# A change to a kernel

A Trainium2 kernel in Tile. Each change is traced through the code before it is run; then its result is given, and at the end why.

## The inputs

From the reference program:

~~~python
D_MODEL = 1024
BATCH = 1
SEQ = 512
DEPTH = 1
PLE_DIM = 256
D_FF = 2816
N_HEADS = 8
N_KV_HEADS = 2
HEAD_DIM = 64
HEADS_PER_GROUP = N_HEADS // N_KV_HEADS
NSA_WIDTH = N_HEADS * HEAD_DIM
KV_WIDTH = N_KV_HEADS * HEAD_DIM
S5_WIDTH = D_MODEL - NSA_WIDTH
S5_GROUP = 16
S5_GROUPS = S5_WIDTH // S5_GROUP
S5_STATE = 64
CMP_LEN = 32
CMP_STRIDE = 16
CMP_HIDDEN = 256
SEL_BLOCK = 64
SEL_TOPK = 16
WINDOW = 512
Q_BLOCK = 128
ROPE_THETA = 10000.0
RMS_EPS = 1e-6
NEG = -1e30
BIG = 1e9
IN_COLS = NSA_WIDTH + 6 * KV_WIDTH + 3 * N_HEADS + S5_WIDTH
kernel_name = "hybrid_nsa_s5_macaron_block"
~~~

The reference program's inputs, by name, type and shape:

~~~text
x: float32 [1, 512, 1024]
p: float32 [1, 1, 512, 256]
norm_ffn1: float32 [1, 1024]
ffn1_w1: float32 [1, 1024, 2816]
ffn1_w3: float32 [1, 1024, 2816]
ffn1_w2: float32 [1, 2816, 1024]
norm_mix: float32 [1, 1024]
w_in: float32 [1, 1024, 1816]
cmp_pe_k: float32 [1, 32, 64]
cmp_pe_v: float32 [1, 32, 64]
cmp_wk1: float32 [1, 2048, 256]
cmp_wk2: float32 [1, 256, 64]
cmp_wv1: float32 [1, 2048, 256]
cmp_wv2: float32 [1, 256, 64]
s5_a_re: float32 [1, 32, 64]
s5_a_im: float32 [1, 32, 64]
s5_log_dt: float32 [1, 32]
s5_b_re: float32 [1, 32, 64, 16]
s5_b_im: float32 [1, 32, 64, 16]
s5_c_re: float32 [1, 32, 16, 64]
s5_c_im: float32 [1, 32, 16, 64]
s5_d: float32 [1, 32, 16]
s5_w_glu: float32 [1, 512, 512]
s5_b_glu: float32 [1, 512]
w_out: float32 [1, 1024, 1024]
norm_ffn2: float32 [1, 1024]
ffn2_w1: float32 [1, 1024, 2816]
ffn2_w3: float32 [1, 1024, 2816]
ffn2_w2: float32 [1, 2816, 1024]
norm_ple: float32 [1, 1024]
w_ple_gate: float32 [1, 1024, 1024]
w_ple: float32 [1, 256, 1024]
norm_final: float32 [1024]
~~~

## The kernel

This version passes the check below. Parts that the changes do not touch are left out, as marked.

~~~python
import math
from contextlib import ExitStack
import numpy as np
import concourse.bass as bass
import concourse.tile as tile
from concourse import mybir
from concourse._compat import with_exitstack
F32 = mybir.dt.float32
FR = mybir.dt.float32r
BF = mybir.dt.bfloat16
I32 = mybir.dt.int32
AF = mybir.ActivationFunctionType
OP = mybir.AluOpType
AX = mybir.AxisListType
D_MODEL = 1024
SEQ = 512
PLE_DIM = 256
D_FF = 2816
KT = D_MODEL // 128
FT_N = D_FF // 128
CHUNKS = [range(0, 6), range(6, 12), range(12, 17), range(17, 22)]
UNIT = 1024
NEG = -1e30
MAGIC = 12582912.0
LOG2E = 1.4426950408889634
NG = 32
GC = 4
NCH = NG // GC
def _ffn_order():
    order = []
    for c, fl in enumerate(CHUNKS):
        order.append(("up", fl[0]))
        if c:
            order.append(("down", c - 1))
        order.extend(("up", f) for f in fl[1:])
    order.append(("down", len(CHUNKS) - 1))
    return order
FFN_ORDER = _ffn_order()
def _unit_widths():
    w = []
    def ffn():
        for kind, i in FFN_ORDER:
            w.extend([UNIT, UNIT] if kind == "up" else [UNIT] * len(CHUNKS[i]))
# ... lines 44 to 53 left out
UNIT_W = _unit_widths()
UNIT_OFF = np.concatenate([[0], np.cumsum(UNIT_W)]).tolist()
@with_exitstack
def block_kernel(ctx: ExitStack, tc: tile.TileContext, a: dict, out: bass.AP):
    nc = tc.nc
    V, S, G, PE = nc.vector, nc.scalar, nc.gpsimd, nc.tensor
    PS = bass.MemoryType.PSUM
    pers = ctx.enter_context(tc.tile_pool(name="pers", bufs=1))
    ring = ctx.enter_context(tc.tile_pool(name="ring", bufs=1))
    psum = ctx.enter_context(tc.tile_pool(name="psum", bufs=2, space=PS))
    dram = ctx.enter_context(tc.tile_pool(name="dram", bufs=1, space=bass.MemoryType.DRAM))
    def bank(tag, shape=(128, 512), dt=F32):
        return psum.tile(list(shape), dt, tag=tag, name="ps_" + tag)
    h = pers.tile([128, KT, SEQ], F32, name="h")
    xv = a["xT"].rearrange("(k p) t -> p k t", p=128)
    gains = pers.tile([128, 4, KT], F32, name="gains")
    nc.scalar.dma_start(gains, a["gains"])
    raws, loads = {}, {}
    def load_unit(i, q):
        w = UNIT_W[i]
        raw = ring.tile([128, UNIT], F32, tag="raw", name="raw", bufs=4)
        src = a["wpack"][128 * UNIT_OFF[i]:128 * UNIT_OFF[i + 1]].rearrange("(p c) -> p c", c=w)
        loads[i] = q.dma_start(raw[:, :w], src)
        raws[i] = raw
# ... lines 78 to 84 left out
    ident = pers.tile([128, 128], F32, name="ident")
    nc.gpsimd.dma_start(ident, a["ident"])
    identb = pers.tile([128, 128], BF, name="identb")
    G.tensor_copy(identb, ident)
    ones = pers.tile([128, 128], F32, name="ones")
    G.memset(ones, 1.0)
    def mm(o, lhsT, rhs, start, stop, **kw):
        PE.matmul(o, lhsT, rhs, start=start, stop=stop, **kw)
    unit_i = [0]
    def unit(raw_only=False, keep=None, sub=None):
        i = unit_i[0]
        unit_i[0] += 1
        w = UNIT_W[i]
        if i not in raws:
            load_unit(i, nc.scalar)
        raw = raws.pop(i)
        if raw_only:
            return raw
        pool, n = (keep, 5) if keep else (ring, 3)
        hi = pool.tile([128, UNIT], FR, tag="hi", name="hi", bufs=n)
        lo = pool.tile([128, UNIT], FR, tag="lo", name="lo", bufs=n)
        for c in ((slice(0, 512), slice(512, w)) if i == 0 else (slice(0, w),)):
            S.copy(hi[:, c], raw[:, c])
            (sub or V).tensor_tensor(lo[:, c], raw[:, c], hi[:, c].bitcast(F32), OP.subtract)
        return hi, lo
    def mm3(o, wh, wl, xh, xl, first, last):
        mm(o, wh, xh, first, False)
        mm(o, wh, xl, False, False)
        mm(o, wl, xh, False, last)
    xpool = ctx.enter_context(tc.tile_pool(name="xpool", bufs=1))
    npool = ctx.enter_context(tc.tile_pool(name="npool", bufs=1))
    class Norm:
        def __init__(self, gi, split=True):
            self.gi = gi
            self.split = split
            if split:
                self.xh = xpool.tile([128, KT, SEQ], FR, tag="xh", name="xh")
                self.xl = xpool.tile([128, KT, SEQ], FR, tag="xl", name="xl")
            self.acc = npool.tile([128, SEQ], F32, tag="acc", name="acc", bufs=1)
        def split_k(self, k):
            g = gains[:, self.gi, k:k + 1]
            S.activation(self.xh[:, k, :], h[:, k, :], AF.Copy, scale=g)
            V.scalar_tensor_tensor(self.xl[:, k, :], h[:, k, :], g, self.xh[:, k, :].bitcast(F32),
                                   OP.mult, OP.subtract)
        def square(self, k, adder):
            if k == 0:
                S.activation(self.acc, h[:, k, :], AF.Square)
            else:
                sq = npool.tile([128, SEQ], F32, tag="sq", name="sq", bufs=1)
                S.activation(sq, h[:, k, :], AF.Square)
                adder.tensor_tensor(self.acc, self.acc, sq, OP.add)
        def feed(self, k):
            if self.split:
                self.split_k(k)
            self.square(k, V)
        def finish(self):
            self.ri, pb = rsqrt_rows([self.acc], 4)
            self.rb = npool.tile([128, SEQ], F32, tag="rb", name="rb", bufs=1)
            V.tensor_copy(self.rb, pb)
    def rsqrt_rows(parts, nb):
# ... lines 145 to 148 left out
        ms, ri, t = (npool.tile([128, 4], F32, tag=n, name=n, bufs=2)[:, :nb] for n in ("ms", "ri", "nt"))
# ... lines 150 to 154 left out
        dg = npool.tile([128, 4, 128], F32, tag="dg", name="dg")[:, :nb]
# ... lines 156 to 160 left out
    def dump_h():
        for k in range(KT):
            nc.sync.dma_start(out.rearrange("(k p) t -> p k t", p=128)[:, k, :], h[:, k, :])
    negh = pers.tile([128, 4], F32, name="negh")
    G.memset(negh, -0.5)
    def ffn(nrm, done, bg=None, first=None):
        wait = next(bg) if bg else None
        with tc.tile_pool(name="ffn", bufs=2, reuse_waits="tile") as fp:
            hid = {}
            def up(f):
# ... lines 171 to 179 left out
                t1 = fp.tile([128, SEQ], F32, tag="t1", name="t1")
                V.tensor_tensor(t1, z[0], nrm.rb, OP.mult)
                S.activation(t1, t1, AF.Silu)
                t3 = fp.tile([128, SEQ], F32, tag="t3", name="t3")
                V.tensor_tensor(t3, z[1], nrm.rb, OP.mult)
                V.tensor_tensor(t3, t1, t3, OP.mult)
                hh = fp.tile([128, SEQ], FR, tag="hh", name="hh", bufs=8)
                hl = fp.tile([128, SEQ], FR, tag="hl", name="hl", bufs=8)
# ... lines 188 to 204 left out
            for kind, i in FFN_ORDER:
                if kind == "up":
                    up(i)
                    for _ in range(2):
                        if wait is not None and i >= wait:
                            wait = next(bg, None)
                else:
                    down(CHUNKS[i], i == len(CHUNKS) - 1)
    s5d = dram.tile([128, NG, 512], F32, tag="s5d", name="s5d")
    fd, md, gd, cd, sd = (s5d[:, :, i:j] for i, j in ((0, 128), (128, 256), (256, 384), (384, 448), (448, 512)))
    r8 = pers.tile([128, NG], F32, name="r8")
    def s5_constants(sp):
        yield 3
        if True:
            def t32(name, n=1):
                return sp.tile([128, n, NG], F32, name=name) if n > 1 else sp.tile([128, NG], F32, name=name)
            def late(dst, src):
                with tc.issue_after(loads[7].ins):
                    nc.scalar.dma_start(dst, src)
            prm = t32("prm", 3)
            late(prm, a["s5_prm"])
            bx = sp.tile([128, 2, NG, 16], F32, tag="bx", name="bx")
            late(bx, a["s5_b"])
            cx = sp.tile([128, 2, NG, 16], F32, name="cx")
            late(cx, a["s5_c"])
            dk = sp.tile([16, NG], F32, name="dk")
            late(dk, a["s5_dT"])
            sgn = sp.tile([128, 2], F32, name="sgn")
# ... lines 233 to 235 left out
            def exp(dst, src, w):
                xc, kk, f, p = (sp.tile([128, w], F32, tag=f"ex{i}", name=f"ex{i}") for i in range(4))
                ii = sp.tile([128, w], I32, tag="exi", name="exi")
# ... lines 239 to 250 left out
            PI = (3.140625, 9.67502593994140625e-4, 1.50995798977e-7)
            def reduce_pi(x, k, ph, mult):
                V.tensor_scalar(k, ph, 1.0 / (mult * math.pi), MAGIC, OP.mult, OP.add)
                V.tensor_scalar(k, k, -MAGIC, None, OP.add)
                src = ph
                for c in PI:
                    V.scalar_tensor_tensor(x, k, -c * mult, src, OP.mult, OP.add)
                    src = x
# ... lines 259 to 268 left out
            J = 9
# ... lines 270 to 329 left out
            b2 = sp.tile([128, 2, NG, 16], F32, name="b2")
            bt = sp.tile([128, NG, 16], F32, tag="bt", name="bt")
            def bc(t):
                return t[:, :, None].to_broadcast([128, NG, 16])
# ... lines 334 to 342 left out
            ft = sp.tile([128, NG, 8, 16], F32, tag="big0", name="ft")
# ... lines 344 to 349 left out
            fs = sp.tile([128, NG, 128], F32, tag="big1", name="fs")
# ... lines 351 to 358 left out
            gt = sp.tile([128, NG, 9, 16], F32, tag="big0", name="gt")
            cp = sp.tile([128, NG, 16], F32, name="cp")
            ct = sp.tile([128, NG, 16], F32, tag="bt", name="ct")
# ... lines 362 to 368 left out
            kt = sp.tile([16, NG, 128], F32, tag="big1", name="kt")
# ... lines 370 to 378 left out
            dd = sp.tile([16, NG, 16], F32, name="dd")
# ... lines 380 to 382 left out
            zz = sp.tile([128, NG, 112], F32, tag="big0", name="zz")
# ... lines 384 to 389 left out
            tcs = sp.tile([128, 2, NG, 64], F32, tag="big1", name="tcs")
            tc_, ts_ = tcs[:, 0], tcs[:, 1]
            w1 = sp.tile([128, NG, 32], F32, tag="bx", name="w1")
# ... lines 393 to 410 left out
    state = {}
    def feed_next(gi, split=True):
        def done(m):
            if m == 0:
                state["n"] = Norm(gi, split)
            state["n"].feed(m)
        return done
# ... lines 418 to 423 left out
    with tc.tile_pool(name="s5c", bufs=1, reuse_waits="tile") as sp:
# ... lines 425 to 432 left out
    ud = dram.tile([512, 8, 64], F32, tag="ud", name="ud")
    qd = dram.tile([64, 8, SEQ], F32, tag="qd", name="qd")
    kd = dram.tile([64, 4, SEQ], F32, tag="kd", name="kd")
    kcd = dram.tile([64, 2, SEQ], F32, tag="kcd", name="kcd")
    vcd = dram.tile([2, 64, SEQ], F32, tag="vcd", name="vcd")
    def mixer(ctx):
        mp = ctx.enter_context(tc.tile_pool(name="mix", bufs=1, reuse_waits="tile"))
        maskq = mp.tile([128, 128], BF, name="maskq")
        maskk = mp.tile([128, 128], BF, name="maskk")
        cmq = mp.tile([128, 4, 32], BF, name="cmq")
        cmk = mp.tile([32, SEQ], BF, name="cmk")
        for dst, n in ((maskq, "maskq"), (maskk, "maskk"), (cmq, "cmaskq"), (cmk, "cmaskk")):
            G.dma_start(dst, a[n])
        sel = mp.tile([48, 8], F32, name="sel")
        nc.scalar.dma_start(sel, a["sel"])
        orow = mp.tile([48, 3], F32, name="orow")
        nc.scalar.dma_start(orow, a["orow"])
        pe = mp.tile([128, 2, 16], F32, name="pe")
        nc.scalar.dma_start(pe, a["pe"])
        w2 = mp.tile([128, 2, 2, 64], F32, name="w2")
        nc.scalar.dma_start(w2, a["cmp_w2"])
        bglu = mp.tile([128, 4], F32, name="bglu")
        nc.scalar.dma_start(bglu, a["b_glu"])
        KA = mp.tile([128, 4, SEQ], FR, name="KA")
        KB = mp.tile([128, 4, SEQ], FR, name="KB")
        KAc = mp.tile([128, 2, 32], FR, name="KAc")
        KBc = mp.tile([128, 2, 32], FR, name="KBc")
        VL = mp.tile([128, 4, 4, 128], FR, name="VL")
        VLc = mp.tile([32, 2, 128], FR, name="VLc")
        gp1 = mp.tile([128, 4, 24], F32, name="gp1")
# ... lines 463 to 465 left out
        zero = mp.tile([128, 64], F32, name="zero")
        G.memset(zero, 0.0)
        tp = ctx.enter_context(tc.tile_pool(name="tmp", bufs=1, reuse_waits="tile"))
        s5x = ExitStack()
        s5w = s5x.enter_context(tc.tile_pool(name="s5w", bufs=2, reuse_waits="tile"))
# ... lines 471 to 474 left out
        def proj(tag="A"):
            wu = unit(sub=G)
            o = bank(tag)
            for k in range(KT):
                sl = slice(k * 128, (k + 1) * 128)
                mm3(o, wu[0][:, sl], wu[1][:, sl], nm.xh[:, k, :], nm.xl[:, k, :], k == 0, k == KT - 1)
            return o
        run = {"before": [], "now": []}
        def act(*args, **kw):
            with ExitStack() as order:
                for ins in run["before"]:
                    order.enter_context(tc.issue_after(ins.ins))
                run["now"].append(S.activation(*args, **kw))
        def new_run(table=None):
            run["before"], run["now"] = run["now"][-8:], []
            if table:
                run["before"] = [tc.keep_in_program_order(S.preload_act_table_set(table))]
        def s5_input():
            for m in range(4):
                o = proj("AD"[m % 2])
                ut = mp.tile([128, 8, 64], F32, tag="ut", name="ut", bufs=2)
# ... lines 496 to 498 left out
                if m % 2:
                    hf = m // 2
                    for s_ in range(8):
                        nc.sync.dma_start(u8[16 * s_:16 * s_ + 16, 16 * hf:16 * hf + 16],
                                          ud[256 * hf:256 * hf + 256, s_].rearrange("(g i) c -> i g c", i=16))
                yield
        cosr = mp.tile([128, SEQ], F32, name="cosr")
        sinr = mp.tile([128, SEQ], F32, name="sinr")
        ropes = []
        for i in range(2):
            raw = tp.tile([128, SEQ], F32, tag=f"r{i + 1}", name="rope")
            nc.gpsimd.dma_start(raw, a["rope"][:, i])
            ropes.append(raw)
        u8 = s5w.tile([128, NG, 64], F32, tag="u8", name="u8", bufs=1)
        def s5_in(j):
            sc = s5w.tile([128, GC, 512], F32, tag="sc", name="sc", bufs=3)
            G.dma_start(sc, s5d[:, GC * j:GC * j + GC])
            co, si = sc[:, :, 384:448], sc[:, :, 448:512]
            w = bank("D", (128, GC, 64))
            for g in range(GC):
                mm(w[:, g], sc[:, g, 0:128], u8[:, GC * j + g], True, True)
            t1, t2 = (s5w.tile([128, GC, 64], F32, tag=n, name=n) for n in ("t1", "t2"))
            V.tensor_tensor(t1, w, co, OP.mult)
# ... lines 522 to 524 left out
            vv = s5w.tile([128, GC, 64], F32, tag="vv", name="vv")
            for g in range(GC):
                V.tensor_tensor_scan(vv[:, g], r8[:, GC * j + g:GC * j + g + 1].to_broadcast([128, 64]), t1[:, g],
                                     0.0, OP.mult, OP.add)
            x1, x2 = (s5w.tile([128, GC, 64], F32, tag=n, name=n) for n in ("t1", "t2"))
            G.tensor_tensor(x2[64:128], vv[0:64], si[0:64], OP.mult)
            G.tensor_tensor(x2[0:64], vv[64:128], si[64:128], OP.mult)
            V.tensor_tensor(x1, vv, co, OP.mult)
            xx = s5w.tile([128, GC, 64], F32, tag="xx", name="xx")
            G.memset(xx[:, :, 0:1], 0.0)
            V.tensor_tensor(xx[:, :, 1:64], x1[:, :, 0:63], x2[:, :, 0:63], OP.add)
            return sc, xx
        def s5_out(j, yc, sc, xx):
            y = bank("D", (64, GC, 128))
            for g in range(GC):
                mm(y[:, g], u8[:, GC * j + g], sc[:, g, 128:256], True, False)
                mm(y[:, g], xx[:, g], sc[:, g, 256:384], False, True)
            half = slice(64 * (j % 2), 64 * (j % 2) + 64)
            S.copy(yc[:, :, half].rearrange("c t (g o) -> c g t o", o=16), y.rearrange("c g (t o) -> c g t o", o=16))
        def s5_back(m, yc):
            p = bank("D", (128, 8, 64))
            for t in range(8):
                PE.transpose(p[:, t], yc[:, t], ident[:64, :64])
            if m < 2:
                yt = mp.tile([128, SEQ], F32, tag="ut", name="yt", bufs=2)
            else:
                yt = npool.tile([128, SEQ], F32, tag=("sq", "dg")[m - 2], name="yt", bufs=1)
            S.copy(yt, p.rearrange("p t c -> p (t c)"))
            yts.append(yt)
        yts = []
        def s5_all():
            pend = s5_in(0)
            yield
            for j in range(NCH):
                nxt = s5_in(j + 1) if j + 1 < NCH else None
                yield
                if j % 2 == 0:
                    ysb = s5w.tile([64, 8, 128], F32, tag="ysb", name="ysb", bufs=1)
# ... lines 563 to 567 left out
        def rotary(dst, tag):
            oa = proj(tag)
            if not hasattr(nm, "rb"):
                nm.finish()
                for t, raw in zip((cosr, sinr), ropes):
                    V.tensor_tensor(t, raw, nm.rb, OP.mult)
            yield
            ob = proj(tag)
            a1, b1, a2, b2 = (tp.tile([128, SEQ], F32, tag=n, name=n) for n in ("r1", "rb1", "r2", "r3"))
            V.tensor_tensor(a1, oa, cosr, OP.mult)
            V.tensor_tensor(a2, oa, sinr, OP.mult)
            V.tensor_tensor(b1, ob, sinr, OP.mult)
            V.tensor_tensor(b2, ob, cosr, OP.mult)
            V.tensor_tensor(a1, a1, b1, OP.subtract)
            V.tensor_tensor(a2, a2, b2, OP.add)
            nc.sync.dma_start(dst[0:32].rearrange("r h t -> h r t"), a1)
            nc.sync.dma_start(dst[32:64].rearrange("r h t -> h r t"), a2)
            yield
        def kq():
            yield from rotary(kd, "A")
            for b in range(4):
                kf = mp.tile([128, SEQ], F32, tag="ra", name="kf", bufs=2)
                nc.sync.dma_start(kf[0:64], kd[:, b])
                nc.sync.dma_start(kf[64:128], kd[:, b])
                S.copy(KA[:, b], kf)
                V.tensor_tensor(KB[0:64, b], kf[0:64], KA[0:64, b].bitcast(F32), OP.subtract)
            yield from rotary(qd[:, 0:4], "B")
        def cmp_kv():
            o = proj()
            ta = mp.tile([128, SEQ], F32, tag="ra", name="ra", bufs=2)
            tb = tp.tile([128, SEQ], F32, tag="rb1", name="rb1")
            V.tensor_tensor(ta, o, cosr, OP.mult)
            V.tensor_tensor(tb[0:64], o[64:128], sinr[64:128], OP.mult)
            V.tensor_tensor(tb[64:128], o[0:64], sinr[0:64], OP.mult)
            V.tensor_tensor(ta[0:64], ta[0:64], tb[0:64], OP.subtract)
            V.tensor_tensor(ta[64:128], ta[64:128], tb[64:128], OP.add)
            for half in range(2):
                nc.sync.dma_start(kcd[32 * half:32 * half + 32].rearrange("r g t -> g r t"),
                                  ta[64 * half:64 * half + 64])
            yield
            o = proj()
            ta = mp.tile([128, SEQ], F32, tag="ra", name="ra", bufs=2)
            V.tensor_tensor(ta, o, nm.rb, OP.mult)
            nc.sync.dma_start(vcd.rearrange("g d t -> (g d) t"), ta)
            yield
        def v_gates():
            wv = [unit(sub=G) for _ in range(3)]
            for b in range(4):
                o = bank("A")
                ov = o[:, :280]
                for k in range(KT):
                    wt = wv[k // 3]
                    sl = slice((k % 3) * 280, (k % 3) * 280 + 280)
                    xs = slice(b * 128, (b + 1) * 128)
                    mm(ov, nm.xh[:, k, xs], wt[0][:, sl], k == 0, False)
                    mm(ov, nm.xh[:, k, xs], wt[1][:, sl], False, False)
                    mm(ov, nm.xl[:, k, xs], wt[0][:, sl], False, k == KT - 1)
                r1 = nm.ri[:, b:b + 1]
                pv = o[:, 0:256].rearrange("p (r d) -> p r d", r=4)
                S.activation(VL[:, b, :, 0:64], pv, AF.Copy, scale=r1)
                V.scalar_tensor_tensor(VL[:, b, :, 64:128], pv, r1, VL[:, b, :, 0:64].bitcast(F32),
                                       OP.mult, OP.subtract)
                V.tensor_scalar(gp1[:, b], o[:, 256:280], r1, -1.0, OP.mult, OP.mult)
                yield
            act(gp1, gp1, AF.Exp)
            V.tensor_scalar(gp1, gp1, 5e35, 1.0, OP.min, OP.add)
        def compress(src, i, pss):
            ev = []
            for g in range(2):
                st = tp.tile([128, SEQ], F32, tag=f"r{g + 1}", name="cst")
                nc.sync.dma_start(st[0:64], src[:, g])
                nc.sync.dma_start(st[64:128, 0:SEQ - 1], src[:, g, 1:SEQ])
                ev.append(st.rearrange("p (j l r) -> p l j r", l=8, r=2)[:, :, :, 0])
            sp = []
            for half in range(2):
                t = tp.tile([128, SEQ], F32, tag=("rb1", "r3")[half], name="cs")
                t = t.rearrange("p (l g j) -> p l g j", l=8, g=2)
                for g in range(2):
                    G.tensor_tensor(t[:, :, g], ev[g],
                                    pe[:, i, 8 * half:8 * half + 8, None].to_broadcast([128, 8, 32]), OP.add)
                sp.append(t)
            ps = bank("D", (63, 256))
            for q in range(4):
                raw = unit(True)
                for lq in range(4):
                    l = 4 * q + lq
                    lo = l // 8
                    xs = sp[lo][:, l % 8].rearrange("p g j -> p (g j)")[:, lo:lo + 63]
                    mm(ps, xs, raw[:, lq * 256:lq * 256 + 256], l == 0, l == 15)
                yield
            pss.append(ps)
        def cmp_all():
            hkv = npool.tile([128, SEQ], F32, tag="acc", name="chid", bufs=1)[:, :252]
            hk, hv = hkv.rearrange("p (i m c) -> i p m c", i=2, m=2)[0], hkv.rearrange("p (i m c) -> i p m c", i=2, m=2)[1]
            pss = []
            yield from compress(kcd, 0, pss)
            yield from compress(vcd.rearrange("g d t -> d g t"), 1, pss)
            for ps, hid in zip(pss, (hk, hv)):
                ht = mp.tile([128, SEQ], F32, tag="ra", name="ht", bufs=2)[:63, :256]
                act(ht, ps, AF.Gelu_apprx_tanh)
                pt = bank("C", (128, 2, 63))
                for m in range(2):
                    PE.transpose(pt[:, m], ht[:, m * 128:m * 128 + 128], ident[:63, :63])
                S.copy(hid, pt)
            p = bank("D", (64, 2, 32))
            for m in range(2):
                mm(p.rearrange("p g j -> p (g j)")[:, 0:63], w2[:, 0, m], hk[:, m], m == 0, m == 1)
            p = p[:, :, 0:31]
            S.copy(KAc[0:64, :, 0:31], p)
            S.copy(KAc[64:128, :, 0:31], p)
            V.tensor_tensor(KBc[0:64, :, 0:31], p, KAc[0:64, :, 0:31].bitcast(F32), OP.subtract)
            for g in range(2):
                p = bank("D", (31, 64))
                for m in range(2):
                    mm(p, hv[:, m, 32 * g:32 * g + 31], w2[:, 1, m], m == 0, m == 1)
                S.copy(VLc[0:31, g, 0:64], p)
                V.tensor_tensor(VLc[0:31, g, 64:128], p, VLc[0:31, g, 0:64].bitcast(F32), OP.subtract)
        def glu():
            for m in range(4):
                yt = yts[m]
                act(yt, yt, AF.Gelu_apprx_tanh)
                S.copy(oh[:, m], yt)
                V.tensor_tensor(ol[:, m], yt, oh[:, m].bitcast(F32), OP.subtract)
            yield
            for m in range(4):
                if m % 2 == 0:
                    wu = unit(sub=G)
                o = bank("A")
                for k in range(4):
                    q = (m * 4 + k) % 8
                    sl = slice(q * 128, (q + 1) * 128)
                    mm3(o, wu[0][:, sl], wu[1][:, sl], oh[:, k], ol[:, k], k == 0, k == 3)
                sg = mp.tile([128, 8, 64], F32, tag="ut", name="sg", bufs=2)
                act(sg.rearrange("p t c -> p (t c)"), o, AF.Sigmoid, bias=bglu[:, m:m + 1])
                yf = mp.tile([128, 8, 64], F32, tag="ra", name="yf", bufs=2)
                G.tensor_tensor(yf.rearrange("p t c -> p (t c)"), oh[:, m].bitcast(F32), ol[:, m].bitcast(F32), OP.add)
                V.tensor_tensor(sg, sg, yf, OP.mult)
                nat = sg.rearrange("p t c -> p c t")
                hv_ = oh[:, 4 + m].rearrange("p (c t) -> p c t", t=8)
                S.copy(hv_, nat)
                V.tensor_tensor(ol[:, 4 + m].rearrange("p (c t) -> p c t", t=8), nat, hv_.bitcast(F32), OP.subtract)
                yield
        def out_half(ks, done=None, sub=None):
            n = len(ks)
            for m in range(KT):
                o = bank("A")
                for j, k in enumerate(ks):
                    q = (m * n + j) % 8
                    if q == 0:
                        wu = unit(sub=sub)
                    sl = slice(q * 128, (q + 1) * 128)
                    mm3(o, wu[0][:, sl], wu[1][:, sl], oh[:, k], ol[:, k], j == 0, j == n - 1)
                V.tensor_tensor(h[:, m], h[:, m], o, OP.add)
                if done:
                    done(m)
                yield
        nmax = mp.tile([128, 4, 3, 8], F32, name="nmax")
        den = mp.tile([128, 4, 3, 8], F32, name="den")
        def scores(qb, env, pool):
            nk = (qb + 1) * 128
            tq = slice(qb * 128, (qb + 1) * 128)
            QA = pool.tile([128, 8, 128], FR, tag="QA", name="QA", bufs=2)
            QB = pool.tile([128, 8, 128], FR, tag="QB", name="QB", bufs=2)
            for hs in (slice(0, 4), slice(4, 8)):
                qf = mp.tile([128, 4, 128], F32, tag="ra", name="qf", bufs=2)
# ... lines 733 to 739 left out
            yield
            n = 4 // (qb + 1)
            for h0, br in [(h0, br) for half in range(2) for br in (1, 2) for h0 in range(4 * half, 4 * half + 4, n)]:
                if True:
                    hn = slice(h0, h0 + n)
                    s_ = bank("BC"[h0 // n % 2])[:, :n * nk].rearrange("p (h k) -> p h k", h=n)
                    for i in range(n):
                        kv = 2 * (br - 1) + (h0 + i) // 4
                        mm(s_[:, i], QA[:, h0 + i], KA[:, kv, :nk], True, False)
                        mm(s_[:, i], QB[0:64, h0 + i], KB[0:64, kv, :nk], False, False)
                        mm(s_[:, i, nk - 128:], identb, maskq, False, True)
                    mc = nmax[:, qb, br, hn]
                    dc = den[:, qb, br, hn]
                    V.tensor_reduce(mc, s_, AX.X, OP.max, negate=True)
                    for i in range(n):
                        act(s_[:, i], s_[:, i], AF.Exp, bias=mc[:, i:i + 1], accum_out=dc[:, i:i + 1])
                    yield
        def shifts():
            for qb in range(4):
                QA, QB = envs[qb]["QA"], envs[qb]["QB"]
                sc = bank("BC"[qb % 2], (128, 8, 32))
                for hd in range(8):
                    g = hd // 4
                    mm(sc[:, hd], QA[:, hd], KAc[:, g], True, False)
                    mm(sc[:, hd], QB[0:64, hd], KBc[0:64, g], False, False)
                    mm(sc[:, hd], identb, cmq[:, qb], False, True)
                mc = nmax[:, qb, 0]
                V.tensor_reduce(mc, sc, AX.X, OP.max, negate=True)
                V.tensor_scalar(mc, mc, 1e25, None, OP.min)
                ec = ap_.tile([128, 8, 32], F32, tag="ec", name="ec", bufs=2)
                V.tensor_tensor(ec, sc, mc[:, :, None].to_broadcast([128, 8, 32]), OP.add)
                act(ec, ec, AF.Exp)
                V.tensor_reduce(den[:, qb, 0], ec, AX.X, OP.add)
            V.tensor_scalar(den[:, :, 0], den[:, :, 0], 1e-30, None, OP.max)
            new_run()
            lw = mp.tile([128, SEQ], F32, tag="ra", name="lw", bufs=2)[:, :96]
            V.tensor_tensor(lw, den.rearrange("p q b h -> p (q b h)"), gp1.rearrange("p q c -> p (q c)"), OP.mult)
            act(lw, lw, AF.Ln)
            V.tensor_tensor(lw, nmax.rearrange("p q b h -> p (q b h)"), lw, OP.subtract)
            cc = mp.tile([128, SEQ], FR, tag="ra", name="cc", bufs=2)[:, :192].rearrange("p (q a c) -> p q a c", q=4, a=2)
            lw = lw.rearrange("p (q c) -> p q c", q=4)
            V.tensor_copy(cc[:, :, 0], lw)
            V.tensor_tensor(cc[:, :, 1], lw, cc[:, :, 0].bitcast(F32), OP.subtract)
            for qb in range(4):
                envs[qb]["cc"] = cc[:, qb].rearrange("p a b -> p (a b)")
        def values(qb, env):
            tq = slice(qb * 128, (qb + 1) * 128)
            QA, QB = env["QA"], env["QB"]
            ct = bank("D", (48, 128))
            PE.transpose(ct, env["cc"].bitcast(F32), ident)
            V.tensor_tensor(QB[64:112], ct[:, None, :].to_broadcast([48, 8, 128]),
                            sel[:, :, None].to_broadcast([48, 8, 128]), OP.mult)
            for g in range(2):
                hs = slice(4 * g, 4 * g + 4)
                qa = QA[:, hs].rearrange("p h q -> p (h q)")
                qbv = QB[0:112, hs].rearrange("p h q -> p (h q)")
                po = bank("D")
                blocks = [(0, 0)] + [(br, kb) for kb in range(qb + 1) for br in (1, 2)]
                for i, (br, kb) in enumerate(blocks):
                    st = bank("C")
                    if br == 0:
                        n = 32
                        mm(st[:n], KAc[:, g], qa, True, False)
                        mm(st[:n], KBc[0:112, g], qbv, False, False)
                        mm(st[:n], identb[:n, :n], cmk[:, None, tq].to_broadcast([n, 4, 128]), False, True)
                        vl = VLc[:, g]
                    else:
                        n = 128
                        kv = 2 * (br - 1) + g
                        ks = slice(kb * 128, (kb + 1) * 128)
                        mm(st, KA[:, kv, ks], qa, True, False)
                        mm(st, KB[0:112, kv, ks], qbv, False, kb < qb)
                        if kb == qb:
                            mm(st, identb, maskk[:, None, :].to_broadcast([128, 4, 128]), False, True)
                        vl = VL[:, kb, kv]
                    e = ap_.tile([128, 512], F32, tag="e", name="e", bufs=3)
                    eh = ap_.tile([128, 512], FR, tag="eh", name="eh", bufs=4)
                    act(e[:n], st[:n], AF.Exp)
                    V.tensor_copy(eh[:n], e[:n])
                    el = ap_.tile([128, 512], FR, tag="el", name="el", bufs=4)
                    (V if i % 2 else G).tensor_tensor(el[:n], e[:n], eh[:n].bitcast(F32), OP.subtract)
                    last = i == len(blocks) - 1
                    mm(po, vl, eh[:n], i == 0, False, skip_group_check=True)
                    mm(po[0:64], vl[:, 0:64], el[:n], False, last, skip_group_check=True)
                    yield
                t = ap_.tile([64, 2, 2, 128], F32, tag="pt", name="pt", bufs=1)
                S.copy(t.rearrange("p a b q -> p (a b q)"), po[64:128])
                o2 = ap_.tile([128, 2, 128], F32, tag="o2", name="o2")
                pv = po[0:64].rearrange("p (a b q) -> p a b q", a=2, b=2)
                for par in range(2):
                    V.tensor_tensor(o2[64 * par:64 * par + 64], pv[:, :, par], t[:, :, par], OP.add)
                S.copy(oh[:, 2 * g:2 * g + 2, tq], o2)
                V.tensor_tensor(ol[:, 2 * g:2 * g + 2, tq], o2, oh[:, 2 * g:2 * g + 2, tq].bitcast(F32), OP.subtract)
        def chain(*gs):
            for g in gs:
                yield from g
        def weave(*gens):
            n = max(c for _, c in gens)
            done = [0] * len(gens)
            for i in range(n):
                for j, (g, c) in enumerate(gens):
                    while done[j] * n < (i + 1) * c:
                        next(g, None)
                        done[j] += 1
        def drain(g):
            for _ in g:
                pass
        oh = xpool.tile([128, KT, SEQ], FR, tag="xh", name="oh")
        ol = xpool.tile([128, KT, SEQ], FR, tag="xl", name="ol")
        envs = {qb: {} for qb in range(4)}
        drain(kq())
        s5g, pg, cg, gg = s5_all(), chain(cmp_kv(), v_gates()), cmp_all(), glu()
        sg = chain(scores(3, envs[3], mp), scores(2, envs[2], mp))
        drain(s5_input())
        drain(rotary(qd[:, 4:8], "B"))
        new_run("exp_and_others")
        weave((s5g, 17), (sg, 34), (pg, 6))
        drain(s5g)
        drain(pg)
        drain(sg)
        s5x.close()
        ap_ = ctx.enter_context(tc.tile_pool(name="att", bufs=2, reuse_waits="tile"))
        s1, s0 = scores(1, envs[1], ap_), scores(0, envs[0], ap_)
        next(s1)
        next(s0)
        for _ in range(8):
            next(cg)
        new_run()
        next(gg)
        drain(cg)
        new_run()
        drain(gg)
        new_run("exp_and_others")
        fill = out_half(range(4, 8), sub=G)
        weave((chain(s1, s0), 12), (fill, 4))
        drain(s1)
        drain(s0)
        shifts()
        new_run("exp_and_others")
        vg = chain(*(values(qb, envs[qb]) for qb in (3, 2, 1, 0)))
        weave((vg, 48), (fill, 4))
        drain(vg)
        drain(fill)
        drain(out_half(range(4), feed_next(2)))
    with ExitStack() as mctx:
        mixer(mctx)
    if DEBUG_STOP == "mix":
        dump_h()
        return
    ffn(state["n"], feed_next(3))
    ng = state["n"]
    with tc.tile_pool(name="gate", bufs=2, reuse_waits="tile") as gp:
        pp = gp.tile([128, 2, SEQ], F32, tag="pp", name="pp", bufs=1)
        nc.scalar.dma_start(pp, a["pT"].rearrange("(k p) t -> p k t", p=128))
        ph = gp.tile([128, 2, SEQ], FR, tag="ph", name="ph", bufs=1)
        pl = gp.tile([128, 2, SEQ], FR, tag="pl", name="pl", bufs=1)
        S.copy(ph, pp)
        V.tensor_tensor(pl, pp, ph.bitcast(F32), OP.subtract)
        ple = gp.tile([128, KT, SEQ], F32, tag="ple", name="ple", bufs=1)
        for m in range(KT):
            if m % 4 == 0:
                wu = unit()
            o = bank("B")
            for k in range(2):
                q = (m * 2 + k) % 8
                sl = slice(q * 128, (q + 1) * 128)
                mm3(o, wu[0][:, sl], wu[1][:, sl], ph[:, k], pl[:, k], k == 0, k == 1)
            S.copy(ple[:, m], o)
        gf = gp.tile([128, KT], F32, tag="gf", name="gf", bufs=1)
        nc.scalar.dma_start(gf, a["gain_f"])
        acc = npool.tile([128, SEQ], F32, tag="acc", name="accf", bufs=1)
        ov = out.rearrange("(k p) t -> p k t", p=128)
        HS = SEQ // 2
        gate_w = []
        for hf in range(2):
            cs = slice(hf * HS, hf * HS + HS)
            for i in range(KT):
                m = i if hf == 0 else KT - 1 - i
                if hf == 0:
                    gate_w.append(unit(keep=gp if m < KT - 3 else None))
                wu = gate_w[m]
                o = bank("AB"[i % 2])[:, :HS]
                for k in range(KT):
                    sl = slice(k * 128, (k + 1) * 128)
                    mm3(o, wu[0][:, sl], wu[1][:, sl], ng.xh[:, k, cs], ng.xl[:, k, cs], k == 0, k == KT - 1)
                if i == 0 and hf == 0:
                    ng.finish()
                t = gp.tile([128, HS], F32, tag="gt", name="gt")
                V.tensor_tensor(t, o, ng.rb[:, cs], OP.mult)
                S.activation(t, t, AF.Sigmoid)
                V.tensor_tensor(t, t, ple[:, m, cs], OP.mult)
                V.tensor_tensor(h[:, m, cs], h[:, m, cs], t, OP.add)
                if i == 0:
                    S.activation(acc[:, cs], h[:, m, cs], AF.Square)
                else:
                    sq = gp.tile([128, HS], F32, tag="gsq", name="gsq")
                    S.activation(sq, h[:, m, cs], AF.Square)
                    if i < KT - 1:
                        V.tensor_tensor(acc[:, cs], acc[:, cs], sq, OP.add)
            _, pb = rsqrt_rows([acc[:, cs], sq], 2)
            for m in range(KT):
                V.scalar_tensor_tensor(ple[:, m, cs], h[:, m, cs], gf[:, m:m + 1], pb, OP.mult, OP.mult)
                if m % 2:
                    nc.sync.dma_start(ov[:, m - 1:m + 1, cs], ple[:, m - 1:m + 1, cs])
DEBUG_STOP = None
def _pack_weights(x):
    f32 = np.float32
    units = []
    def add(arr):
        units.append(np.ascontiguousarray(arr, dtype=f32).reshape(-1))
    def up_tile(w, f):
        add(w[:, f * 128:(f + 1) * 128].reshape(KT, 128, 128).transpose(1, 0, 2))
    def m_major(w, ms, ks):
        tiles = [w[k * 128:(k + 1) * 128, m * 128:(m + 1) * 128] for m in ms for k in ks]
        for i in range(0, len(tiles), 8):
            add(np.concatenate(tiles[i:i + 8], axis=1))
    def ffn(w1, w3, w2):
        for kind, i in FFN_ORDER:
            if kind == "up":
                up_tile(w1, i)
                up_tile(w3, i)
            else:
                m_major(w2, range(KT), CHUNKS[i])
    ffn(x["ffn1_w1"][0], x["ffn1_w3"][0], x["ffn1_w2"][0])
    w_in = x["w_in"][0]
    q = w_in[:, :512].reshape(D_MODEL, 8, 2, 32)
    kv = [w_in[:, 512 + 128 * i:640 + 128 * i] for i in range(6)]
    kc, vc, ks, vs, kw, vw = kv
    g = w_in[:, 1280:1304].reshape(D_MODEL, 8, 3).transpose(0, 2, 1).reshape(D_MODEL, 24)
    u = w_in[:, 1304:]
    kk = np.concatenate([ks, kw], axis=1).reshape(D_MODEL, 4, 2, 32)
    for half in range(2):
        up_tile(kk[:, :, half].reshape(D_MODEL, 128), 0)
    for pair in range(2):
        if pair:
            for m in range(4):
                up_tile(u, m)
        for half in range(2):
            up_tile(q[:, 4 * pair:4 * pair + 4, half].reshape(D_MODEL, 128), 0)
    up_tile(kc.reshape(D_MODEL, 2, 2, 32).transpose(0, 2, 1, 3).reshape(D_MODEL, 128), 0)
    up_tile(vc, 0)
    vt = np.concatenate([vs, vw, g], axis=1).reshape(KT, 128, 280).transpose(1, 0, 2)
    add(vt[:, 0:3])
    add(vt[:, 3:6])
    add(vt[:, 6:8])
    for w in (x["cmp_wk1"][0], x["cmp_wv1"][0]):
        w = w.reshape(16, 128, 256).transpose(1, 0, 2)
        for i in range(4):
            add(w[:, 4 * i:4 * i + 4])
    m_major(x["s5_w_glu"][0], range(4), range(4))
    m_major(x["w_out"][0], range(8), range(4, 8))
    m_major(x["w_out"][0], range(8), range(4))
    ffn(x["ffn2_w1"][0], x["ffn2_w3"][0], x["ffn2_w2"][0])
    m_major(x["w_ple"][0], range(8), range(2))
    m_major(x["w_ple_gate"][0], range(8), range(8))
    assert [len(t) // 128 for t in units] == UNIT_W
    return np.concatenate(units)
def _rope_tables():
    inv = np.float32(10000.0) ** (-np.arange(32, dtype=np.float32) / np.float32(32))
    ang = np.arange(SEQ, dtype=np.float32)[None, :] * inv.astype(np.float32)[:, None]
    t = np.stack([np.cos(ang.astype(np.float64)), np.sin(ang.astype(np.float64))], axis=1).astype(np.float32)
    return np.tile(t, (4, 1, 1))
def prep(x):
# ... lines 1003 to 1014 left out
    def dup(v):
        return np.concatenate([v, v], axis=0)
    re, im = x["s5_a_re"][0].T, x["s5_a_im"][0].T
    ldt = np.broadcast_to(x["s5_log_dt"][0][None, :], (64, NG))
    b_re, b_im = (x[n][0].transpose(1, 0, 2) for n in ("s5_b_re", "s5_b_im"))
    c_re, c_im = (x[n][0].transpose(2, 0, 1) for n in ("s5_c_re", "s5_c_im"))
    def pair(r, i):
        return c(np.stack([np.concatenate([r, i], axis=0), np.concatenate([i, r], axis=0)], axis=1))
    sg = np.ones((128, 2), f32)
    sg[:64, 0] = -1
    sg[64:, 1] = -1
    pe = np.stack([x["cmp_pe_k"][0].reshape(16, 128).T, x["cmp_pe_v"][0].reshape(16, 128).T], axis=1)
    w2 = np.stack([x["cmp_wk2"][0].reshape(2, 128, 64).transpose(1, 0, 2),
                   x["cmp_wv2"][0].reshape(2, 128, 64).transpose(1, 0, 2)], axis=1)
    return {
        "xT": c(x["x"][0].T),
        "pT": c(x["p"][0, 0].T),
        "wpack": _pack_weights(x),
        "gains": c(np.stack([x["norm_ffn1"][0], x["norm_mix"][0], x["norm_ffn2"][0], x["norm_ple"][0]])
                   .reshape(4, KT, 128).transpose(2, 0, 1)),
        "gain_f": c(x["norm_final"].reshape(KT, 128).T),
        "ident": np.eye(128, dtype=f32),
# ... lines 1037 to 1052 left out
def kernel(**inputs):
    import concourse.bacc as bacc
    from concourse.bass_utils import run_bass_kernel_spmd
    arrays = prep(inputs)
    nc = bacc.Bacc("TRN2", target_bir_lowering=False, num_devices=1)
    aps = {n: nc.dram_tensor("in_" + n, v.shape, mybir.dt.from_np(v.dtype), kind="ExternalInput").ap()
           for n, v in arrays.items()}
    out = nc.dram_tensor("out_0", (D_MODEL, SEQ), F32, kind="ExternalOutput").ap()
    with tile.TileContext(nc, schedule_with_timeline_sim=True) as tc:
        block_kernel(tc, aps, out)
    r = run_bass_kernel_spmd(nc, [{"in_" + n: v for n, v in arrays.items()}], core_ids=[0])
    return np.ascontiguousarray(r.results[0]["out_0"].T)[None]
~~~

## The check

Each version is built for the chip and then run in the instruction-level simulator with its race detector on. The run must end, and the outputs must be finite and agree with the reference within bounds. A version can fail by a data race, a semaphore race, a deadlock, NaN or inf, wrong values, a read of memory that it has not written, or a refusal by the build. The simulator fills memory that was never written with NaN and refuses most reads of bytes that still belong to an earlier tile. Tile gives a tile its slot at its first write; tiles of one tag take their slots in the order in which the code first writes them, while other ready work may be reordered; a deadlock over slots is found when the kernel is built.

## Change 1, to the kernel above

~~~diff
--- before.py
+++ after.py
@@ -535,12 +535,16 @@
             V.tensor_tensor(xx[:, :, 1:64], x1[:, :, 0:63], x2[:, :, 0:63], OP.add)
             return sc, xx
         def s5_out(j, yc, sc, xx):
-            y = bank("D", (64, GC, 128))
-            for g in range(GC):
-                mm(y[:, g], u8[:, GC * j + g], sc[:, g, 128:256], True, False)
-                mm(y[:, g], xx[:, g], sc[:, g, 256:384], False, True)
-            half = slice(64 * (j % 2), 64 * (j % 2) + 64)
-            S.copy(yc[:, :, half].rearrange("c t (g o) -> c g t o", o=16), y.rearrange("c g (t o) -> c g t o", o=16))
+            y = bank("D", (128, GC // 2, 128))
+            for i in range(GC // 2):
+                for lhs, cols, start in ((u8[:, GC * j:GC * j + GC], slice(128, 256), True),
+                                         (xx, slice(256, 384), False)):
+                    for p in range(2):
+                        g = 2 * i + p
+                        mm(y[64 * p:64 * p + 64, i], lhs[:, g], sc[:, g, cols], start, not start)
+            for p in range(2):
+                dst = yc[:, :, 64 * (j % 2):64 * (j % 2) + 64].rearrange("c t (i p o) -> p c i t o", p=2, o=16)[p]
+                S.copy(dst, y[64 * p:64 * p + 64].rearrange("c i (t o) -> c i t o", o=16))
         def s5_back(m, yc):
             p = bank("D", (128, 8, 64))
             for t in range(8):
@@ -631,7 +635,7 @@
                 yield
             act(gp1, gp1, AF.Exp)
             V.tensor_scalar(gp1, gp1, 5e35, 1.0, OP.min, OP.add)
-        def compress(src, i, pss):
+        def windows(src, i, dst):
             ev = []
             for g in range(2):
                 st = tp.tile([128, SEQ], F32, tag=f"r{g + 1}", name="cst")
@@ -639,36 +643,35 @@
                 nc.sync.dma_start(st[64:128, 0:SEQ - 1], src[:, g, 1:SEQ])
                 ev.append(st.rearrange("p (j l r) -> p l j r", l=8, r=2)[:, :, :, 0])
             sp = []
-            for half in range(2):
-                t = tp.tile([128, SEQ], F32, tag=("rb1", "r3")[half], name="cs")
+            for half, t in enumerate(dst):
                 t = t.rearrange("p (l g j) -> p l g j", l=8, g=2)
                 for g in range(2):
                     G.tensor_tensor(t[:, :, g], ev[g],
                                     pe[:, i, 8 * half:8 * half + 8, None].to_broadcast([128, 8, 32]), OP.add)
                 sp.append(t)
-            ps = bank("D", (63, 256))
-            for q in range(4):
-                raw = unit(True)
-                for lq in range(4):
-                    l = 4 * q + lq
-                    lo = l // 8
-                    xs = sp[lo][:, l % 8].rearrange("p g j -> p (g j)")[:, lo:lo + 63]
-                    mm(ps, xs, raw[:, lq * 256:lq * 256 + 256], l == 0, l == 15)
-                yield
-            pss.append(ps)
+            return sp
         def cmp_all():
-            hkv = npool.tile([128, SEQ], F32, tag="acc", name="chid", bufs=1)[:, :252]
-            hk, hv = hkv.rearrange("p (i m c) -> i p m c", i=2, m=2)[0], hkv.rearrange("p (i m c) -> i p m c", i=2, m=2)[1]
-            pss = []
-            yield from compress(kcd, 0, pss)
-            yield from compress(vcd.rearrange("g d t -> d g t"), 1, pss)
-            for ps, hid in zip(pss, (hk, hv)):
-                ht = mp.tile([128, SEQ], F32, tag="ra", name="ht", bufs=2)[:63, :256]
-                act(ht, ps, AF.Gelu_apprx_tanh)
-                pt = bank("C", (128, 2, 63))
-                for m in range(2):
-                    PE.transpose(pt[:, m], ht[:, m * 128:m * 128 + 128], ident[:63, :63])
-                S.copy(hid, pt)
+            kt = [tp.tile([128, SEQ], F32, tag=n, name="cs") for n in ("rb1", "r3")]
+            sps = windows(kcd, 0, kt), windows(vcd.rearrange("g d t -> d g t"), 1, (cosr, sinr))
+            ps = bank("D", (128, 256))
+            for l in range(16):
+                if l % 2 == 0:
+                    raw = unit(True)
+                lo, n = l // 8, 64 - l // 8
+                for i in range(2):
+                    xs = sps[i][lo][:, l % 8].rearrange("p g j -> p (g j)")[:, lo:64]
+                    w = (2 * i + l % 2) * 256
+                    mm(ps[64 * i:64 * i + n], xs, raw[:, w:w + 256], l == 0, l == 15)
+                if l % 2:
+                    yield
+            ht = mp.tile([128, SEQ], F32, tag="ra", name="ht", bufs=2)[:, :256]
+            act(ht, ps, AF.Gelu_apprx_tanh)
+            pt = bank("C", (128, 2, 128))
+            for m in range(2):
+                PE.transpose(pt[:, m], ht[:, m * 128:m * 128 + 128], ident)
+            hid = npool.tile([128, SEQ], F32, tag="acc", name="chid", bufs=1)[:, :256].rearrange("p (m c) -> p m c", m=2)
+            S.copy(hid, pt)
+            hk, hv = hid[:, :, 0:63], hid[:, :, 64:127]
             p = bank("D", (64, 2, 32))
             for m in range(2):
                 mm(p.rearrange("p g j -> p (g j)")[:, 0:63], w2[:, 0, m], hk[:, m], m == 0, m == 1)
@@ -754,8 +757,8 @@
                     for i in range(n):
                         act(s_[:, i], s_[:, i], AF.Exp, bias=mc[:, i:i + 1], accum_out=dc[:, i:i + 1])
                     yield
-        def shifts():
-            for qb in range(4):
+        def compressed(*qbs):
+            for qb in qbs:
                 QA, QB = envs[qb]["QA"], envs[qb]["QB"]
                 sc = bank("BC"[qb % 2], (128, 8, 32))
                 for hd in range(8):
@@ -770,6 +773,8 @@
                 V.tensor_tensor(ec, sc, mc[:, :, None].to_broadcast([128, 8, 32]), OP.add)
                 act(ec, ec, AF.Exp)
                 V.tensor_reduce(den[:, qb, 0], ec, AX.X, OP.add)
+                yield
+        def shifts():
             V.tensor_scalar(den[:, :, 0], den[:, :, 0], 1e-30, None, OP.max)
             new_run()
             lw = mp.tile([128, SEQ], F32, tag="ra", name="lw", bufs=2)[:, :96]
@@ -871,13 +876,13 @@
         drain(gg)
         new_run("exp_and_others")
         fill = out_half(range(4, 8), sub=G)
-        weave((chain(s1, s0), 12), (fill, 4))
-        drain(s1)
-        drain(s0)
+        sg = chain(compressed(3, 2), s1, compressed(1), s0, compressed(0))
+        weave((sg, 16), (fill, FILL))
+        drain(sg)
         shifts()
         new_run("exp_and_others")
         vg = chain(*(values(qb, envs[qb]) for qb in (3, 2, 1, 0)))
-        weave((vg, 48), (fill, 4))
+        weave((vg, 48), (fill, 8 - FILL))
         drain(vg)
         drain(fill)
         drain(out_half(range(4), feed_next(2)))
@@ -941,6 +946,7 @@
                 V.scalar_tensor_tensor(ple[:, m, cs], h[:, m, cs], gf[:, m:m + 1], pb, OP.mult, OP.mult)
                 if m % 2:
                     nc.sync.dma_start(ov[:, m - 1:m + 1, cs], ple[:, m - 1:m + 1, cs])
+FILL = 4
 DEBUG_STOP = None
 def _pack_weights(x):
     f32 = np.float32
@@ -982,10 +988,9 @@
     add(vt[:, 0:3])
     add(vt[:, 3:6])
     add(vt[:, 6:8])
-    for w in (x["cmp_wk1"][0], x["cmp_wv1"][0]):
-        w = w.reshape(16, 128, 256).transpose(1, 0, 2)
-        for i in range(4):
-            add(w[:, 4 * i:4 * i + 4])
+    wk, wv = (x[n][0].reshape(16, 128, 256).transpose(1, 0, 2) for n in ("cmp_wk1", "cmp_wv1"))
+    for i in range(8):
+        add(np.concatenate([wk[:, 2 * i:2 * i + 2], wv[:, 2 * i:2 * i + 2]], axis=1))
     m_major(x["s5_w_glu"][0], range(4), range(4))
     m_major(x["w_out"][0], range(8), range(4, 8))
     m_major(x["w_out"][0], range(8), range(4))
~~~

### Trace

1. The hunks, in order.
 - `s5_out`: `y` on tag D becomes (128, 2, 128). Odd groups move to partitions 64 to 127, and two `S.copy` calls replace one.
 - `compress` becomes `windows(src, i, dst)`, which only builds window tiles. Its matmuls move out.
 - `cmp_all`: one (128, 256) bank D holds K in rows 0-63 and V in rows 64-127. V windows go into `cosr` and `sinr`. There is one Gelu, one pair of 128x128 transposes, and `hid` of 256 columns on tag acc.
 - `shifts` is split: `compressed(*qbs)` is a generator using banks B and C, tag ec, `nmax` and `den`.
 - The schedule gives `sg` weight 16 with `FILL` and `8 - FILL`. `FILL = 4` is a module global.
 - `_pack_weights`: the cmp units interleave K and V.

2. `s5_out` matmuls. For i=0 the order is u8 p=0 (g=0, rows 0-63, start), u8 p=1 (g=1, rows 64-127, start), xx p=0 (stop), xx p=1 (stop). For i=1 it is the same with g=2, 3 and columns 128-255. Does the start for p=1 erase the open sum for p=0? The Trainium skill (PSUM) says a first matmul clears the bank only over the 32-partition quadrants it writes, and groups in different quadrants are independent. p=0 owns quadrants 0 and 1, p=1 owns 2 and 3. The i=1 start does clear the bits of i=0's columns, but both i=0 groups have already received their second matmul, and data is kept. The sums hold.

3. Operands of those matmuls. `u8[:, GC*j:GC*j+GC][:, g]` is [128, 64], the same as `u8[:, GC*j+g]`. `xx[:, g]` is [128, 64]. The rhs `sc[:, g, cols]` is [128, 128]. K is 128, so all share one row tile; M is 64 at output partition 0 or 64. Different column tiles may write one bank. The column position follows the output's start partition, and 64 is a legal start.

4. The copies. `yc` is [64, 8, 128]. The slice of 64 columns splits as (i p o) = 2·2·16, so the column is 32i+16p+o = 16(2i+p)+o = 16g+o, the former `(g o)` layout. Source `y[64p:64p+64]` becomes c, i, t, o = 64, 2, 8, 16, and the destination has the same shape. For j=0 columns 0-63 fill, for j=1 columns 64-127; j=7 again fills the upper half. p=1 reads PSUM partitions 64-127 and writes SBUF 0-63, like `S.copy(t..., po[64:128])` with a 64-row `t`. Each instruction has one contiguous partition range per operand. Nothing is left unwritten.

5. `windows` reads. `st[64:128, 511]` is never loaded. Does any window touch it now that column 63 is used at every `l`? `ev` takes t = 16j + 2l + 0. The maximum is 16·31+14 = 510, which was loaded from `src[:, g, 511]`. So j=31 is finite, and NaN does not enter.

6. Slots in `windows`. The K call writes `st` to r1 and r2, then G writes rb1 and r3. The V call re-takes r1 and r2 after the K adds have read them, and writes `cosr` and `sinr`. No V `st` waits on a matmul, so the chain r1 → G add → r1 has no cycle. The later matmuls read rb1, r3, `cosr` and `sinr`, and no later writer of these appears before them.

7. Is `cosr` or `sinr` still needed when overwritten? Readers are `rotary` and `cmp_kv`. `kq` is drained first, `rotary(qd[:, 4:8], "B")` is drained next, and `pg`, which holds `cmp_kv`, is drained by `drain(pg)` before the first `next(cg)`. `v_gates` and `glu` read neither. Program order is right, and dependency tracking on these tiles orders the G write after the V reads.

8. Weight indexing. Unit q holds wk[2q], wk[2q+1], wv[2q], wv[2q+1], 256 columns each. For l=0: w=0 (K) and 512 (V). For l=9: unit 4, w=256 and 768. For l=15: unit 7, the same. These match `(2*i + l%2)*256`. The former code used 4+4 units of 1024, the new one 8 of 1024, so the width assertion and all following unit numbers agree.

9. The accumulation. For l=0..7, `xs` is columns 0:64 into 64 rows. For l=8..15, columns 1:64 into rows 0..62 of each half. Row r therefore sums column r (first half) and r+1 (second half), as before. Rows 63 and 127 get only the first eight terms: finite and written. The K start covers quadrants 0, 1 and the V start 2, 3. 63 rows still lie in those quadrants, so bits stay set and rows 0-62 accumulate.

10. Does it matter that the stop does not write row 63? Start covers 64 rows, stop at l=15 covers 63, and `act(ht, ps, ...)` reads 128. On hardware the stop flag has no effect by the Trainium skill (PSUM), and a partial sum may be read. A builder or simulator group check is another matter: `values` passes `skip_group_check=True` where its stop covers fewer partitions than its start, and this code does not. In `scores`, the stop on `s_[:, i, nk - 128:]` covers fewer columns without the flag, so stops are not demanded per column. Per partition or per quadrant is not shown. By quadrant, 63 rows close both. This remains a residual risk, with no printed line that refuses it.

11. After the bank. `ht` is [128, 256], written whole by the Gelu. `PE.transpose(pt[:, m], ht[:, 128m:128m+128], ident)` is 128x128, and `pt` is 1024 bytes per partition. Finite rows 63 and 127 cannot poison others through the identity. `hid` is (128, 2, 128); `hk = 0:63`, `hv = 64:127`. `hv[:, m, 32:63]` for g=1 reads hid columns 96-126, inside V's rows. Column 31 of K (g=0, j=31) is dropped by `p[:, :, 0:31]`.

12. Yields. The loop yields at odd l: eight times, equal to the former 4+4. The eight `next(cg)` stop at the same place, before the Gelu. Then `next(gg)` and `drain(cg)` keep the Gelu run together. Tag D is held by one tile instead of two, tag C is used once, ra once less. The acc slot was released by `nm.finish()`'s reads well before, and is next used by `Norm(2)`.

13. `compressed`. `compressed(3, 2)` runs after `drain(cg)`, so `KAc` and `KBc` are filled. QA/QB of blocks 3 and 2 exist from the drained scores. Blocks 1 and 0 had their first `next`. `QB[0:64]` is read before `values` writes `QB[64:112]`. `ap_` exists by then, since generators run lazily.
 Banks: qb 3, 1 take C, and 2, 0 take B, two buffers each, with each tile consumed by the V reduction and add before its generator yields. No held bank crosses a yield.

14. Activation order. The Exps of `compressed` fall in the `new_run("exp_and_others")` run, as the scores' do. `shifts` starts with the max over `den[:, :, 0]` after `drain(sg)`, so all four blocks are written. `new_run()` then precedes the Ln, as before.

15. `weave((sg, 16), (fill, 4))`: i=0 advances sg once and fill once, and the rest interleave. `8 - FILL` is 4. `drain` finishes either. `FILL` is bound at module load, before the call.

16. Forecast. Numbers, slots and written bytes agree at each traced place. The riskiest new access is the Gelu read of rows 63 and 127, which the matmuls with the stop do not write. The l<8 matmuls with `lo:64` write them, and the quadrants of the 63-row stop are the same ones. The remaining doubt is a group check at finer grain, and the partition-64 outputs for fp32 matmuls. A pass is the likelier end.

Verdict before the run: it passes the check (chance of passing: 80 in 100).

### Result

The version passed the check.

## Why change 1 passed

A near version deadlocked:

~~~text
DeadlockException: Deadlock detected!
Tile raw_4219 (needed by I-4220, InstDMACopy from kernel.py::76) is waiting for a slot of tag 'raw' (without tag= or offset=, a tile's tag is its name) of pool 'ring' (bufs=4); all of that tag's slots are held by raw_4195, raw_4201, raw_4207, raw_4213.
Tile cs_4188 (needed by I-4189, InstTensorTensor from kernel.py::650) is waiting for a slot of tag 'rb1' of pool 'tmp' (bufs=1); all of that tag's slots are held by cs_4176.
Tile cs_4191 (needed by I-4192, InstTensorTensor from kernel.py::650) is waiting for a slot of tag 'r3' of pool 'tmp' (bufs=1); all of that tag's slots are held by cs_4179.
[cut]
~~~

From that version to this one:

~~~diff
--- before.py
+++ after.py
@@ -636,5 +636,5 @@
             act(gp1, gp1, AF.Exp)
             V.tensor_scalar(gp1, gp1, 5e35, 1.0, OP.min, OP.add)
-        def windows(src, i, tags):
+        def windows(src, i, dst):
             ev = []
             for g in range(2):
@@ -644,6 +644,5 @@
                 ev.append(st.rearrange("p (j l r) -> p l j r", l=8, r=2)[:, :, :, 0])
             sp = []
-            for half, tag in enumerate(tags):
-                t = tp.tile([128, SEQ], F32, tag=tag, name="cs")
+            for half, t in enumerate(dst):
                 t = t.rearrange("p (l g j) -> p l g j", l=8, g=2)
                 for g in range(2):
@@ -653,5 +652,6 @@
             return sp
         def cmp_all():
-            sps = windows(kcd, 0, ("rb1", "r3")), windows(vcd.rearrange("g d t -> d g t"), 1, ("rb1", "r3"))
+            kt = [tp.tile([128, SEQ], F32, tag=n, name="cs") for n in ("rb1", "r3")]
+            sps = windows(kcd, 0, kt), windows(vcd.rearrange("g d t -> d g t"), 1, (cosr, sinr))
             ps = bank("D", (128, 256))
             for l in range(16):
~~~

The place most easily broken is the lifetime of the K windows. The matmul loop reads K from `sps[0]` and V from `sps[1]` at every `l`: the first K window is read until `l` = 7, the second until 15. The first K and V windows must therefore be live together, and so must the second ones. Tags rb1 and r3 have one slot each.

In the near version both `windows` calls took `("rb1", "r3")`. Its message shows `cs_4188` waiting for rb1 held by `cs_4176`, and `cs_4191` waiting for r3 held by `cs_4179`; by the order of the calls these are V waiting for K. K's rb1 tile is freed only after its `l` = 7 matmul, which the code writes behind V matmuls into the same `ps`. Those need the V windows, so the cycle closes. The four `raw` slots stay held too, because each unit carries K and V weights. `raw_4219`, likely the fifth, waits as a consequence.

Here `(cosr, sinr)` receives V, so V needs no new slot. Both already hold slots in `mp`, and their last readers, `rotary` and `cmp_kv`, are drained before the first `next(cg)`. K alone takes rb1 and r3. The deciding rule comes from the code and the message: a one-slot tag cannot supply a second tile that the first tile's release depends on.

The trace in hindsight. The forecast was right. Steps 6 and 7 decided it: V goes into `cosr` and `sinr`, whose readers are finished. Step 6 did not set out that K must live to `l` = 15 beside V, nor count the four `raw` slots; the near message shows both. 

The pass settles for the checker the doubts of steps 10 and 16: the read of rows 63 and 127, which the stop at `l` = 15 does not write, and the outputs starting at partition 64, are accepted. It settles neither for a chip, which was not run. Parts of `s5_all` and of `scores` are left out, so the caller's loop in step 4 and the `QA`/`QB` writes in step 13 rest partly on unseen lines.

To carry over. When two sequential passes are merged into one interleaved accumulation, check that every operand tile of both can be live together in its tag's slots, or that a reused tile's last reader is written before the new write.
